# A change to a kernel

A Trainium2 kernel in Tile. Each change is traced through the code before it is run; then its result is given, and at the end why.

## The inputs

From the reference program:

~~~python
D_MODEL = 1024
BATCH = 1
SEQ = 1024
DEPTH = 1
D_MIX = D_MODEL
HEAD_DIM = 64
N_Q_HEADS = (D_MIX // 2) // HEAD_DIM
N_KV_HEADS = 2
Q_PER_KV = N_Q_HEADS // N_KV_HEADS
D_ATTN = N_Q_HEADS * HEAD_DIM
D_KV = N_KV_HEADS * HEAD_DIM
WINDOW = 128
ATTN_BLOCK = 128
ROPE_THETA = 10000.0
D_S5 = D_MIX // 4
S5_GROUP = 16
S5_GROUPS = D_S5 // S5_GROUP
S5_STATE = 64
D_LRU = D_MIX - D_ATTN - D_S5
LRU_HEADS = 4
LRU_HEAD_DIM = D_LRU // LRU_HEADS
LRU_CONV = 4
LRU_C = 8.0
D_IN = D_ATTN + 2 * D_KV + D_S5 + 2 * D_LRU
SPLITS = (D_ATTN, D_ATTN + D_KV, D_ATTN + 2 * D_KV, D_ATTN + 2 * D_KV + D_S5, D_ATTN + 2 * D_KV + D_S5 + D_LRU)
D_FF = ((8 * D_MODEL // 3 + 127) // 128) * 128
FFN_CONV = 3
ALPHA = (2 * DEPTH) ** 0.25
BETA = (8 * DEPTH) ** -0.25
LN_EPS = 1e-5
RMS_EPS = 1e-6
kernel_name = 'hymba_swa_s5_rglru_deepnorm_trunk'
_first_inputs = setup_inputs
_narrow_inputs = setup_inputs
~~~

The reference program's inputs, by name, type and shape:

~~~text
x: float32 [1, 1024, 1024]
w_in: float32 [1, 1024, 1536]
b_in: float32 [1, 1536]
attn_sinks: float32 [1, 8]
s5_a_re: float32 [1, 16, 64]
s5_a_im: float32 [1, 16, 64]
s5_b_re: float32 [1, 16, 64, 16]
s5_b_im: float32 [1, 16, 64, 16]
s5_c_re: float32 [1, 16, 16, 64]
s5_c_im: float32 [1, 16, 16, 64]
s5_d: float32 [1, 256]
s5_log_dt: float32 [1, 16]
s5_glu_w: float32 [1, 256, 256]
s5_glu_b: float32 [1, 256]
lru_conv_w: float32 [1, 4, 256]
lru_conv_b: float32 [1, 256]
lru_wx: float32 [1, 4, 64, 64]
lru_bx: float32 [1, 256]
lru_wa: float32 [1, 4, 64, 64]
lru_ba: float32 [1, 256]
lru_a_param: float32 [1, 256]
mix_norm_g: float32 [1, 1024]
w_out: float32 [1, 1024, 1024]
b_out: float32 [1, 1024]
ln1_g: float32 [1, 1024]
ln1_b: float32 [1, 1024]
ffn_w_gate: float32 [1, 1024, 2816]
ffn_w_up: float32 [1, 1024, 2816]
ffn_conv_w: float32 [1, 3, 2816]
ffn_conv_b: float32 [1, 2816]
ffn_w_down: float32 [1, 2816, 1024]
ln2_g: float32 [1, 1024]
ln2_b: float32 [1, 1024]
~~~

## The kernel

This version passes the check below. Parts that the changes do not touch are left out, as marked.

~~~python
import itertools
import math
from contextlib import contextmanager
from contextlib import ExitStack
import concourse.bass as bass
import concourse.tile as tile
from concourse import mybir
from concourse._compat import with_exitstack
F32 = mybir.dt.float32
F32R = mybir.dt.float32r
I32 = mybir.dt.int32
AF = mybir.ActivationFunctionType
ALU = mybir.AluOpType
MULT, ADD, SUB, MAX, MIN = ALU.mult, ALU.add, ALU.subtract, ALU.max, ALU.min
AHEAD = 1
LAG = (0, 2, 3, 7)
NPRE = 17
ROUND = (0, 4, 1, 2, 5, 3)
NA, MS_BY = 0, "pppp"
WARM = 3
FIRST = ((0, 1), (0, 2), (1, 1), (1, 2), (2, 1), (2, 2), (0, 3))
CUT, SUMS_BY, PARTS_BY = 2, "pvpppvvp", "vvvppvvv"
ORDER = ('xr0', 'xr0', 'xr1', 'gg0', 'xr1', 'gg0', 'k0', 'gg1', 'k0', 'gg1', 'q0', 'q1', 'q0', 'q1', 'v0', 'q3', 'q2', 'q2', 'q3', 'v0')
AGENDA = {
    "ap": (91, 99, 101, 101, 101, 102, 102, 102, 102, 102, 103, 113),
    "q3": (24, 28, 28),
    "ms": (16, 19, 32, 40),
    "raw": (44, 142, 209),
    "q1": (13, 14, 14),
    "q0": (12, 12, 14),
    "zl": (22, 24, 24, 26, 30, 32, 34, 34),
    "w": (21, 40, 41, 48, 83, 83),
    "s5": (2, 2, 4, 4, 6, 6, 6, 9, 9, 11, 12, 12, 13, 29),
    "lru0": (3, 7, 10, 12, 12, 12, 12, 13, 15, 34),
    "xb": (103, 103, 104, 105, 105, 106, 107, 111),
    "v": (20, 26),
    "lru1": (9, 12, 12, 14, 17, 18, 20, 30, 34, 44),
    "q2": (17, 22, 26),
    "k": (10, 10, 11),
    "zi": (24, 30, 30, 34, 38, 40, 42, 42),
    "xp": (111, 111, 111, 112, 115, 116, 117, 118, 118, 119),
}
L = 1024
D = 1024
NK = D // 128
NB = L // 128
NFF = 22
NG = 16
CH = 16
NS = 64
NP = NG // 2
T5 = 8
NC5 = L // T5
ALPHA = 2.0 ** 0.25
LN_EPS = 1e-5
RMS_EPS = 1e-6
MAGIC = 12582912.0
LN2_HI = 0.693359375
LN2_LO = -2.12194440e-4
PI2_1 = 6.28125
PI2_2 = 0.0019340515136718750
PI2_3 = 1.2556659146e-06
ROWS = [("b_in", 12), ("s5_glu_b", 2), ("lru_conv_w", 8), ("lru_conv_b", 2), ("lru_bx", 2), ("lru_ba", 2),
        ("lru_a_param", 2), ("mix_norm_g", 8), ("ln1_g", 8), ("ln1_b", 8), ("ffn_conv_w", 66), ("ffn_conv_b", 22)]
ROW0 = {}
# ... lines 66 to 69 left out
NROWS = _r
class Trunk:
    def __init__(self, ctx, tc, I):
        self.tc, self.nc, self.I = tc, tc.nc, I
        self.wq, self.wraw, self.wpair = [], {}, {}
        self.sq = {}
        self.n_load = self.n_split = self.n_got = 0
        P = lambda name, bufs, **kw: ctx.enter_context(tc.tile_pool(name=name, bufs=bufs, **kw))
        self.cst = P("cst", 1)
        self.sm = P("sm", 1)
        self.s4 = P("s4", 47)
        self.yp = P("yp", 3)
        self.ps_ = P("ps", 8, space=bass.MemoryType.PSUM)
        self.dr = P("dr", 1, space=bass.MemoryType.DRAM)
    def big(self, shape, name, dt=F32):
        return self.s4.tile(shape, dt, tag="s4", name=name)
    def ps(self, shape, name):
        return self.ps_.tile(shape, F32, tag="ps", name=name)
    def small(self, shape, name, dt=F32):
        n = 4
        for s in shape[1:]:
            n *= s
        for lim, bufs in ((64, 64), (512, 12)):
            if n <= lim:
                return self.sm.tile(shape, dt, tag=f"sm{lim}", name=name, bufs=bufs)
        return self.big(shape, name, dt)
    def T(self, out, in_):
        k = in_.shape[0]
        self.nc.tensor.transpose(out, in_, self.ident[:k, :k])
    def col(self, name, i=0):
        j = ROW0[name] + i
        return self.cols[:, j:j + 1]
    def split(self, hi, lo, src, scale=None, e=None):
        nc = self.nc
        e = e or nc.vector
        if scale is None:
            self.hi = nc.scalar.activation(hi, src, AF.Copy)
            e.tensor_tensor(out=lo, in0=src, in1=hi.bitcast(F32), op=SUB)
        else:
            nc.scalar.activation(hi, src, AF.Copy, scale=scale)
            nc.vector.scalar_tensor_tensor(out=lo, in0=src, scalar=scale, in1=hi.bitcast(F32), op0=MULT, op1=SUB)
    @contextmanager
    def after(self, ins):
        if ins is None:
            yield
            return
        bb = self.nc.cur_bb.bb.instructions
        last = bb[-1]
        yield
        bb = self.nc.cur_bb.bb.instructions
        k = next(i for i in reversed(range(len(bb))) if bb[i] is last) + 1
        dep = mybir.DependencyInfo(mybir.DependencyClass.NoSync, mybir.DependencyReason.DATA)
        for i in bb[k:]:
            self.tc.add_manual_dep(i, ins.name, dep, reason="after")
    def mm3(self, out, a, b, first, last, more=False):
        nc = self.nc
        (ah, al), (bh, bl) = a, b
        self.mm = nc.tensor.matmul(out, ah, bh, start=first, stop=False, skip_group_check=more)
        nc.tensor.matmul(out, ah, bl, start=False, stop=False, skip_group_check=more)
        nc.tensor.matmul(out, al, bh, start=False, stop=last, skip_group_check=more)
    def wplan(self, *units):
        self.wq.extend(units)
    def w_cols(self, name, f):
        return self.I[name][f], None
    def w_rows(self, name, kt, scale=None):
        return self.I[name][0, kt * 128:(kt + 1) * 128, :], scale
    def wload(self, n):
        while self.n_load < min(n, len(self.wq)):
            src, _ = self.wq[self.n_load]
            raw = self.big(list(src.shape), "wraw")
            self.nc.sync.dma_start(out=raw, in_=src)
            self.wraw[self.n_load] = raw
            self.n_load += 1
    def wsplit(self, n):
        while self.n_split < min(n, len(self.wq)):
            i = self.n_split
            self.wload(i + 1)
            raw = self.wraw.pop(i)
            sh = list(raw.shape)
            hi, lo = self.big(sh, "whi", F32R), self.big(sh, "wlo", F32R)
            sc = self.wq[i][1]
            self.split(hi, lo, raw, sc and self.col(*sc))
            self.wpair[i] = (hi, lo)
            self.n_split += 1
    def wget(self, ahead=2):
        i = self.n_got
        self.n_got += 1
        self.wsplit(i + 1 + ahead)
        self.wload(self.n_split + 2)
        return self.wpair.pop(i)
    def consts(self):
        nc, I = self.nc, self.I
        c = self.cst.tile([128, 392 + NROWS], F32, name="pack")
        nc.sync.dma_start(out=c, in_=I["pack"])
        self.ident, self.mask = c[:, 0:128], c[:, 128:384]
        self.sinks, self.cols = c[:, 384:392], c[:, 392:392 + NROWS]
        self.ones = self.cst.tile([128, 2], F32, name="ones")
        nc.gpsimd.memset(self.ones, 1.0)
        self.mhalf = self.cst.tile([128, 8], F32, name="mhalf")
        nc.gpsimd.memset(self.mhalf, -0.5)
    def acc_exp(self, out, x, nm):
        nc = self.nc
        v = nc.vector
        sh = list(x.shape)
        t = lambda s, dt=F32: self.small(sh, f"{nm}_{s}", dt)
        xc, n, r, p, e = t("x"), t("n"), t("r"), t("p"), t("e", I32)
        v.tensor_scalar(xc, x, -87.0, 88.0, MAX, MIN)
        v.tensor_scalar(n, xc, 1.4426950408889634, MAGIC, MULT, ADD)
        v.tensor_scalar(n, n, MAGIC, None, SUB)
        v.scalar_tensor_tensor(r, n, -LN2_HI, xc, MULT, ADD)
        v.scalar_tensor_tensor(r, n, -LN2_LO, r, MULT, ADD)
        v.tensor_scalar(p, r, 1.0 / 5040, None, MULT)
        for k in (720, 120, 24, 6, 2, 1):
            v.scalar_tensor_tensor(p, p, 1.0 / k, r, ADD, MULT)
        v.tensor_scalar(e, n, 127.0, 8388608.0, ADD, MULT)
        v.scalar_tensor_tensor(out, p, 1.0, e.bitcast(F32), ADD, MULT)
    def cmul(self, orr, oi, a, b, shape, nm, eng=None, eng2=None):
        e = eng or self.nc.vector
        e2 = eng2 or e
        (ar, ai), (br, bi) = a, b
# ... lines 190 to 195 left out
        e.tensor_tensor(out=t1, in0=ai, in1=bi, op=MULT)
        e.tensor_tensor(out=orr, in0=orr, in1=t1, op=SUB)
        e2.tensor_tensor(out=oi, in0=ar, in1=bi, op=MULT)
        e2.tensor_tensor(out=t2, in0=ai, in1=br, op=MULT)
        e2.tensor_tensor(out=oi, in0=oi, in1=t2, op=ADD)
    def s5_loads(self):
        nc, I = self.nc, self.I
        self.s5p = self.big([128, 536], "s5pack")
        nc.sync.dma_start(out=self.s5p, in_=I["s5_pack"])
        self.s5dd = self.big([2 * CH, NP, CH], "s5dd")
        nc.sync.dma_start(out=self.s5dd, in_=I["s5_dd"])
    def s5(self, ud):
        nc, I = self.nc, self.I
        v, po, S = nc.vector, nc.gpsimd, self.small
        prm = self.s5p[:, 0:24]
        br, bi, Cr, Ci = (self.s5p[:, 24 + i * 128:152 + i * 128].rearrange("p (r c) -> p r c", c=CH) for i in range(4))
# ... lines 212 to 214 left out
        lam_re = S([128, NP], "s5lr")
        v.tensor_scalar(lam_re, a_re, -1e-4, None, MIN)
        ang, n, r = S([128, NP], "s5ang"), S([128, NP], "s5n"), S([128, NP], "s5r")
        v.tensor_tensor(out=ang, in0=dt, in1=lam_im, op=MULT)
        v.tensor_scalar(n, ang, 1.0 / (2 * math.pi), MAGIC, MULT, ADD)
        v.tensor_scalar(n, n, MAGIC, None, SUB)
        v.scalar_tensor_tensor(r, n, -PI2_1, ang, MULT, ADD)
        v.scalar_tensor_tensor(r, n, -PI2_2, r, MULT, ADD)
        v.scalar_tensor_tensor(r, n, -PI2_3, r, MULT, ADD)
        v.tensor_scalar(r, r, math.pi, -math.pi, MIN, MAX)
        x = S([128, NP], "s5x")
        v.tensor_tensor(out=x, in0=dt, in1=lam_re, op=MULT)
        yield
        snh, sn, cs, q = S([128, NP], "s5snh"), S([128, NP], "s5sn"), S([128, NP], "s5cs"), S([128, NP], "s5q")
        nc.scalar.activation(snh, r, AF.Sin, scale=0.5)
        nc.scalar.activation(sn, r, AF.Sin)
        decay = S([128, NP], "s5dec")
# ... lines 232 to 252 left out
        for m in (1, 2, 4):
            sh = [128, NP, m]
            self.cmul(Pr[:, :, m + 1:2 * m + 1], Pi[:, :, m + 1:2 * m + 1],
                      (Pr[:, :, 1:m + 1], Pi[:, :, 1:m + 1]),
                      (Pr[:, :, m:m + 1].to_broadcast(sh), Pi[:, :, m:m + 1].to_broadcast(sh)), sh, f"s5p{m}")
        v.tensor_scalar(nr, Pr[:, :, 1], 1.0, None, SUB)
        v.tensor_tensor(out=cr, in0=nr, in1=lam_re, op=MULT)
        v.tensor_tensor(out=t, in0=Pi[:, :, 1], in1=lam_im, op=MULT)
# ... lines 261 to 263 left out
        v.tensor_tensor(out=t, in0=nr, in1=lam_im, op=MULT)
        v.tensor_tensor(out=ci, in0=ci, in1=t, op=SUB)
        v.tensor_tensor(out=ci, in0=ci, in1=den, op=MULT)
        sh = [128, NP, CH]
        Br, Bi = S(sh, "s5Br"), S(sh, "s5Bi")
        self.cmul(Br, Bi, (br, bi), (cr.unsqueeze(2).to_broadcast(sh), ci.unsqueeze(2).to_broadcast(sh)), sh, "s5bb")
        yield
        sh = [128, NP, T5, CH]
        pw = lambda X, o: X[:, :, o:o + T5].unsqueeze(3).to_broadcast(sh)
        bc = lambda X: X.unsqueeze(2).to_broadcast(sh)
        CAr, CAi = self.big(sh, "s5CAr"), self.big(sh, "s5CAi")
# ... lines 275 to 295 left out
        WT = []
# ... lines 297 to 316 left out
        CA = []
# ... lines 318 to 361 left out
        U, H = self.s5U, []
# ... lines 363 to 392 left out
        dy = self.dr.tile([NG, CH, T5, NC5], F32, name="dy")
        yg = []
        for h in range(2):
            Y = self.big([128, 8, NC5], f"s5Y{h}")
# ... lines 397 to 440 left out
    def s5_bounce(self, h, ud):
        nc = self.nc
        nc.sync.dma_start(out=self.du[h * 8:h * 8 + 8].rearrange("g c j t -> (g c) (j t)"),
                          in_=ud.rearrange("p j t -> p (j t)"))
        Ut = self.big([128, 8, NC5], f"s5U{h}")
        for k in range(T5):
            nc.sync.dma_start(out=Ut[k * CH:(k + 1) * CH],
                              in_=self.du[h * 8:h * 8 + 8, :, T5 - 1 - k, :].rearrange("g c t -> c g t"))
        self.s5U.append(Ut)
# ... lines 450 to 454 left out
            pt = self.ps([128, 4, 128], "xp")
# ... lines 456 to 463 left out
    def quads(self, n):
        return tuple([self.big([128, 2, 512], f"{n}{s}", F32R) for _ in range(4)] for s in "hl")
    def proj_half(self, W, X, hf, nm):
        hi, lo = W
        p = self.ps([128, 512], nm)
        xh, xl = X[hf]
        for k in range(NK):
            j, i = divmod(k, 2)
            self.mm3(p, (hi[:, k, :], lo[:, k, :]), (xh[j][:, i, :], xl[j][:, i, :]), k == 0, k == NK - 1)
        return p
    def in_half(self, W, f, hf, t, func=AF.Identity):
        p = self.proj_half(W, self.X, hf, "pin")
        self.nc.scalar.activation(t[:, hf * 512:(hf + 1) * 512], p, func, bias=self.col("b_in", f))
    def lru_setup(self):
        nc, I = self.nc, self.I
        v, S = nc.vector, self.small
        lw = self.cst.tile([128, 2, 2, 128], F32, name="lw")
# ... lines 481 to 498 left out
        self.lc = self.cst.tile([128, 2], F32, name="lc")
        self.lnc = self.cst.tile([128, 2], F32, name="lnc")
        v.tensor_scalar(self.lc, sp, 4.0, None, MULT)
        v.tensor_scalar(self.lnc, sp, -4.0, None, MULT)
        self.lb = self.cst.tile([128, 4], F32, name="lb")
        self.lh = [self.cst.tile([128, 1], F32, name=f"lh{i}") for i in range(2)]
        j = ROW0["lru_bx"]
        v.tensor_scalar(self.lb, self.cols[:, j:j + 4], 0.5, None, MULT)
    def lru(self, xr, hf):
# ... lines 508 to 511 left out
        T = [{}, {}]
        xcs = []
        def conv(i):
            if i == 0:
                xcs.append(self.big([128, 2, 512], "lxc"))
            xc = xcs[0][:, i]
            cw = lambda k: self.col("lru_conv_w", 2 * k + i)
            v.tensor_scalar(xc, xr[i][:, s], cw(3), self.col("lru_conv_b", i), MULT, ADD)
            for k in (2, 1, 0):
                d = 3 - k
                a = 0 if hf else d
                v.scalar_tensor_tensor(xc[:, a:], xr[i][:, o + a - d:o + 512 - d], cw(k), xc[:, a:], MULT, ADD)
            T[i]["xc"] = xc
        def gates(i):
            xc = T[i]["xc"]
            g = self.big([128, 2, 512], "lg")
            for q, w, b in ((0, self.lw[1], self.lb[:, 2 + i:3 + i]), (1, self.lw[0], self.lb[:, i:i + 1])):
                p = self.ps([128, 512], "lp")
                nc.tensor.matmul(p, w[:, i, :], xc, start=True, stop=True)
                nc.scalar.activation(g[:, q], p, AF.Tanh, scale=0.5, bias=b)
            am = self.big([128, 2, 512], "lam")
            c, n = self.lc[:, i:i + 1], self.lnc[:, i:i + 1]
            nc.scalar.activation(am[:, 0], g[:, 0], AF.Exp, scale=n, bias=n)
            nc.scalar.activation(g[:, 0], g[:, 0], AF.Tanh, scale=c, bias=c)
            nc.scalar.activation(am[:, 1], am[:, 0], AF.Square)
            T[i].update(g=g, am=am)
        def mids(i):
            t = T[i]
            v.scalar_tensor_tensor(t["am"][:, 1], t["am"][:, 1], 1.0, t["g"][:, 0], ADD, MULT)
            v.scalar_tensor_tensor(t["g"][:, 1], t["g"][:, 1], 1.0, t["xc"], ADD, MULT)
# ... lines 542 to 552 left out
        for i in range(2):
            m = T[i]["am"][:, 1]
            nc.scalar.activation(m, m, AF.Sqrt)
            if hf == 0:
                nc.gpsimd.memset(m[:, 0:1], 1.0)
        yield
        for i in range(2):
# ... lines 560 to 572 left out
    def rope0(self, t):
        sw = self.big([128, L], "rsw")
        for q in range(4):
            o = (q ^ 1) * 32
            self.nc.sync.dma_start(out=sw[q * 32:q * 32 + 32, :], in_=t[o:o + 32, :])
        return sw
    def rope1(self, t, sw):
        nc = self.nc
        nc.vector.tensor_tensor(out=t, in0=t, in1=self.cos, op=MULT)
        nc.gpsimd.tensor_tensor(out=sw, in0=sw, in1=self.sin, op=MULT)
        nc.vector.tensor_tensor(out=t, in0=t, in1=sw, op=ADD)
    def halves(self, t, nm):
        hi, lo = self.big([128, L], nm + "h", F32R), self.big([128, L], nm + "l", F32R)
        self.split(hi, lo, t)
        return hi, lo
    def stack_k(self, hl):
        self.kd = []
        for g in range(2):
            ts = [self.big([128, L], f"kd{g}", F32R) for _ in range(2)]
            for t, x in zip(ts, hl):
                for q in range(2):
                    self.nc.sync.dma_start(out=t.bitcast(F32)[q * 64:q * 64 + 64, :],
                                           in_=x.bitcast(F32)[g * 64:g * 64 + 64, :])
            self.kd.append(ts)
    def stack_q(self, hl):
        dma = self.nc.sync.dma_start
        b = self.big([128, L], "qb", F32R)
        h, l, o = (t.bitcast(F32) for t in hl + (b,))
        dma(out=o[0:64, :], in_=h[64:128, :])
        dma(out=o[64:128, :], in_=l[64:128, :])
        dma(out=h[64:128, :], in_=l[0:64, :])
        self.q += [hl[0], b]
    def turn(self, t, nm):
        sw = self.rope0(t)
        yield
        self.rope1(t, sw)
        hl = self.halves(t, nm)
        yield
        (self.stack_k if nm == "k" else self.stack_q)(hl)
        yield
    def v_tok(self, vt, h):
        if h == 0:
            self.v = [[self.big([128, NB, 2, 64], "vtok", F32R) for _ in range(2)] for _ in range(2)]
            for t in self.v[0] + self.v[1]:
                self.nc.gpsimd.memset(t.bitcast(F32)[:, :, 0], 0.0)
        pt = self.ps([128, 4, 128], "vp")
        for i in range(4):
            tb = h * 4 + i
            self.T(pt[:, i, :], vt[:, tb * 128:(tb + 1) * 128])
        for g in range(2):
            self.split(*(x[:, h * 4:h * 4 + 4, 1] for x in self.v[g]), pt[:, :, g * 64:g * 64 + 64])
    def at0(self, u):
        nc = self.nc
        v = nc.vector
        S = self.small
        tb, g = u["u"]
        qs = slice(tb * 128, (tb + 1) * 128)
        s0 = 0 if tb else 128
        k0 = tb * 128 - 128 + s0
        pr = [self.ps([128, 2, 256], f"sc{q}") for q in range(2)]
        for j in range(4):
            for i, k in enumerate(self.kd[g]):
                nc.tensor.matmul(pr[j // 2][:, j % 2, s0:], self.q[4 * g + j][:, qs], k[:, k0:k0 + 256 - s0],
                                 start=i == 0, stop=i == 1)
        sm = self.big([128, 4, 256], "smx")
        mx, dn, es = S([128, 4], "mx"), S([128, 4], "dn"), S([128, 4], "es")
        sk = self.sinks[:, g * 4:g * 4 + 4]
        for hp in range(2):
            for q in range(2):
                j = hp * 2 + q
                v.tensor_tensor_reduce(out=sm[:, j, s0:], in0=pr[hp][:, q, s0:], in1=self.mask[:, s0:], scale=1.0,
                                       scalar=-3.0e38, op0=ADD, op1=MAX, accum_out=mx[:, j:j + 1])
        v.scalar_tensor_tensor(mx, mx, 0.125, sk, MULT, MAX)
        v.tensor_tensor(out=es, in0=sk, in1=mx, op=SUB)
        v.tensor_scalar(mx, mx, -1.0, None, MULT)
        for j in range(4):
            nc.scalar.activation(sm[:, j, s0:], sm[:, j, s0:], AF.Exp, scale=0.125, bias=mx[:, j:j + 1],
                                 accum_out=dn[:, j:j + 1])
        nc.scalar.activation(es, es, AF.Exp)
        v.tensor_tensor(out=dn, in0=dn, in1=es, op=ADD)
        v.reciprocal(dn, dn)
        for j in range(NA):
            nc.scalar.activation(sm[:, j, s0:], sm[:, j, s0:], AF.Copy, scale=dn[:, j:j + 1])
        p = sm[:, NA:, s0:]
        nc.gpsimd.tensor_tensor(out=p, in0=p, in1=dn[:, NA:].unsqueeze(2).to_broadcast([128, 4 - NA, 256 - s0]), op=MULT)
        u.update(sm=sm, cs=(0, 1) if tb else (1,))
    def at1(self, u):
        sm = u.pop("sm")
        pT = u["pT"] = [self.big([128, 2, 4, 128], "pT", F32R) for _ in range(2)]
        for c in u["cs"]:
            pt = self.ps([128, 4, 128], "ptp")
            for j in range(4):
                self.T(pt[:, j, :], sm[:, j, c * 128:(c + 1) * 128])
            self.split(pT[0][:, c], pT[1][:, c], pt)
    def at2(self, u):
        nc, (tb, g), cs = self.nc, u["u"], u["cs"]
        ph, pl = u.pop("pT")
        py = self.ps([128, 2, 128], "py")
        vh, vl = (x[:, tb - 1:tb + 1] if tb else x[:, 0:1] for x in self.v[g])
        mms = [(q, i, v, p[:, c, q::2]) for q in range(2) for i, c in enumerate(cs) for v, p in ((vh, ph), (vh, pl), (vl, ph))]
        for n, (q, i, v, p) in enumerate(mms[6 * len(cs) // 2:-1] + mms[:3 * len(cs)] + mms[-1:]):
            w = v[:, i, 0 if q else 1:].rearrange("p z d -> p (z d)")
            nc.tensor.matmul(py if q else py[0:64], w, p, start=n == 0, stop=n + 1 == len(mms))
        c = slice(tb % 4 * 128, (tb % 4 + 1) * 128)
        hi, lo = (X[2 * g + tb // 4][:, :, c] for X in self.MA)
        nc.scalar.activation(hi, py, AF.Copy)
        nc.vector.tensor_tensor(out=lo, in0=py, in1=hi.bitcast(F32), op=SUB)
        y = self.yp.tile([128, 2, 128], F32, tag="y", name="y")
        nc.scalar.activation(y, py, AF.Square)
        s = self.small([128, 128], "ysq")
        nc.gpsimd.tensor_tensor(out=s, in0=y[:, 0], in1=y[:, 1], op=ADD)
        if g:
            nc.gpsimd.tensor_tensor(out=s, in0=s, in1=self.ss_a.pop(tb), op=ADD)
        self.ss_a[tb] = s
    def at3(self, u):
        nc, (tb, g) = self.nc, u["u"]
        if g:
            p = self.ps([128, 1], "ssp")
            nc.tensor.matmul(p, self.ss_a.pop(tb), self.ones[:, 0:1], start=True, stop=True)
            a = self.small([128, 1], "ssq")
            nc.vector.tensor_scalar(a, p, ALPHA ** 2 / 512, ALPHA ** 2 * RMS_EPS, MULT, ADD)
            self.rsqrt(self.r[0][:, tb:tb + 1], a)
    def sumsq0(self, ys, key):
        sq = self.big([128, 2, 512], "sq")
        for i, y in enumerate(ys):
            self.nc.scalar.activation(sq[:, i], y, AF.Square)
        self.nc.gpsimd.tensor_tensor(out=sq[:, 0], in0=sq[:, 0], in1=sq[:, 1], op=ADD)
        self.sq[key] = sq
    def sumsq1(self, key, n, r):
        nc = self.nc
        sq = self.sq.pop(key)
        p = self.ps([128, 4], "ssp")
        for t in range(4):
            nc.tensor.matmul(p[:, t:t + 1], sq[:, 0, t * 128:(t + 1) * 128], self.ones[:, 0:1], start=True, stop=True)
        a = self.small([128, 4], "ssa")
        nc.vector.tensor_scalar(a, p, ALPHA ** 2 / n, ALPHA ** 2 * RMS_EPS, MULT, ADD)
        self.rsqrt(r, a)
    def rsqrt(self, r, a):
        self.pow(r, a)
        self.newton(r, a)
    def pow(self, r, a):
        self.nc.gpsimd.tensor_tensor(out=r, in0=a, in1=self.mhalf[:, :a.shape[1]], op=ALU.pow)
    def newton(self, r, a):
        v = self.nc.vector
        t = self.small(list(a.shape), "rst")
        if a.shape[1] == 1:
            v.scalar_tensor_tensor(t, r, a, r, MULT, MULT)
        else:
            v.tensor_tensor(out=t, in0=r, in1=a, op=MULT)
            v.tensor_tensor(out=t, in0=t, in1=r, op=MULT)
        v.tensor_scalar(t, t, -0.5, 1.5, MULT, ADD)
        v.tensor_tensor(out=r, in0=r, in1=t, op=MULT)
    def bcast(self, name):
        t = self.big([128, D], name)
        self.nc.sync.dma_start(out=t, in_=self.I[name].to_broadcast([128, D]))
        return t
    def z_load(self, tb):
        z = self.big([128, D], f"z{tb}")
        self.nc.sync.dma_start(out=z, in_=self.I["x"][0, tb * 128:(tb + 1) * 128, :])
        self.z.append(z)
    def z_init(self, tb):
        z = self.z[tb]
        self.nc.gpsimd.tensor_tensor(out=z, in0=z, in1=self.bo, op=ADD)
    def out_group(self, kts, W, M, r, tb):
        nc = self.nc
        mh, ml = M
        c = slice(tb % 4 * 128, (tb % 4 + 1) * 128)
        for h in range(2):
            s = slice(h * 512, (h + 1) * 512)
            p = self.ps([128, 512], "po")
            for i, kt in enumerate(kts):
                j, e = 2 * (kt // 2 % 2) + tb // 4, kt % 2
                self.mm3(p, (mh[j][:, e, c], ml[j][:, e, c]), (W[i][0][:, s], W[i][1][:, s]), i == 0, i == len(kts) - 1)
            nc.vector.scalar_tensor_tensor(self.z[tb][:, s], p, r[:, tb:tb + 1], self.z[tb][:, s], MULT, ADD)
    def ln_stats(self, bn, eps, sqrt=False):
        v, S = self.nc.vector, self.small
        mv, r = S([128, 2], "mv"), S([128, 1], "rs")
        v.bn_aggr(mv, bn)
        a = S([128, 1], "lna")
        v.tensor_scalar(a, mv[:, 1:2], eps, None, ADD)
        if sqrt:
            self.nc.scalar.activation(r, a, AF.Sqrt)
            v.reciprocal(r, r)
        else:
            self.pow(r, a)
        return mv, a, r
    def x1_block(self, tb):
        nc = self.nc
        po = nc.gpsimd
        h, src = tb // 4, self.z[tb]
        nc.sync.dma_start(out=self.x1d[tb], in_=src)
# ... lines 764 to 770 left out
        for q in range(2):
            pt = self.ps([128, 4, 128], "xp")
            for i in range(4):
                k = q * 4 + i
                self.T(pt[:, i, :], src[:, k * 128:(k + 1) * 128])
            for j in range(2):
                f = self.F[q, h][j][:, c]
                for i in range(2):
                    k = q * 4 + 2 * j + i
                    nc.scalar.activation(f[:, i, :], pt[:, 2 * j + i, :], AF.Identity, scale=self.col("ln1_g", k),
                                         bias=self.col("ln1_b", k))
                if (q, h) != (0, 1):
                    hi, lo = (X[j][:, c] for X in self.B["b", q, h])
                    nc.scalar.activation(hi, f, AF.Copy)
                    po.tensor_tensor(out=lo, in0=f, in1=hi.bitcast(F32), op=SUB)
    def x1_blocks(self):
        for tb in range(NB):
            self.x1_block(tb)
            yield
    def t_blocks(self):
        cs = (0, CUT), (CUT, 4)
        eng = {"v": self.nc.vector, "p": self.nc.gpsimd}
        for i, c in enumerate(cs):
            for j, t in enumerate((1, 3, 2, 4)):
                self.x1_sums(t, c, eng[SUMS_BY[4 * i + j]])
            yield
        for i, t in enumerate((2, 1, 3, 4)):
            for j, c in enumerate(cs):
                self.x1_parts(t, c, eng[PARTS_BY[2 * i + j]])
                yield
    def raw_steps(self):
        while True:
            self.raws(self.n_raw + 1)
            yield
    def part_steps(self):
        while True:
            self.a_parts(self.n_part + 1)
            yield
    def x1_sums(self, n, c, e):
        a, b, o = {1: ((0, 1), (0, 0), (0, 0)), 2: ((1, 1), (0, 0), (1, 1)), 3: ((1, 1), (0, 1), (0, 1)),
                   4: ((1, 0), (1, 1), (1, 0))}[n]
        for j in range(2):
            a_, b_, o_ = (self.F[k][j][:, c[0]:c[1]] for k in (a, b, o))
            e.tensor_tensor(out=o_, in0=a_, in1=b_, op=SUB)
    def x1_parts(self, n, c, e):
        k = {1: (0, 0), 2: (1, 1), 3: (0, 1), 4: (1, 0)}[n]
        if ("t", n) not in self.B:
            self.B["t", n] = tuple([self.big([128, 4, 2, 128], f"xt{n}", F32R) for _ in range(2)] for _ in range(2))
        for j in range(2):
            hi, lo = (X[j][:, c[0]:c[1]] for X in self.B["t", n])
            src = self.F[k][j][:, c[0]:c[1]]
            self.nc.scalar.activation(hi, src, AF.Copy)
            e.tensor_tensor(out=lo, in0=src, in1=hi.bitcast(F32), op=SUB)
    def a_sums(self, n):
        po = self.nc.gpsimd
        (a11, a12), (a21, a22) = ((w[:, 0:4, :], w[:, 4:8, :]) for w in self.raw[n])
        s12, s34 = self.big([128, 2, 4, 128], "s12"), self.big([128, 2, 4, 128], "s34")
        s1, s2, s3, s4 = s12[:, 0], s12[:, 1], s34[:, 0], s34[:, 1]
        po.tensor_tensor(out=s1, in0=a21, in1=a22, op=ADD)
        po.tensor_tensor(out=s2, in0=s1, in1=a11, op=SUB)
        po.tensor_tensor(out=s3, in0=a11, in1=a21, op=SUB)
        po.tensor_tensor(out=s4, in0=a12, in1=s2, op=SUB)
        return {1: s1, 2: s2, 3: s3, 4: s4}
    A_OF = {1: ("a", 0, 0), 2: ("a", 0, 1), 3: ("s", 4), 4: ("a", 1, 1), 5: ("s", 1), 6: ("s", 2), 7: ("s", 3)}
    B_OF = {1: ("b", 0, 0), 2: ("b", 1, 0), 3: ("b", 1, 1), 4: ("t", 4), 5: ("t", 1), 6: ("t", 2), 7: ("t", 3)}
    def plan_ffn(self):
        order = list(FIRST)
        for n in range(NFF):
            order += [(n + (p == 0), p or 1) for p in (6, 2, 5, 7, 0, 3, 4)
                      if (n + (p == 0), p or 1) not in FIRST and (p or n + 1 < NFF)]
        self.prods, self.parts, self.raw, self.ssum, self.F, self.B = order, {}, {}, {}, {}, {}
        self.n_raw = self.n_part = 0
        self.GF = GF = [(0, 1)] + [tuple(range(i, i + 4)) for i in range(2, NFF, 4)]
        self.x1d = self.dr.tile([NB, 128, D], F32, name="x1d")
        self.hd = [self.dr.tile([128, L], F32, name=f"hd{f}") for f in range(NFF)]
    def raws(self, n):
        while self.n_raw < min(n, NFF):
            i = self.n_raw
            name = ("ffn_w_gate", "ffn_w_up")[i % 2]
            self.raw[i] = [self.big([128, NK, 128], f"raw{j}") for j in range(2)]
            for j in range(2):
                self.nc.sync.dma_start(out=self.raw[i][j], in_=self.I[name][i // 2 * 2 + j])
            self.n_raw += 1
    def a_parts(self, n):
        while self.n_part < min(n, len(self.prods)):
            s, p = self.prods[self.n_part]
            self.raws(s + 1)
            k = self.A_OF[p]
            if k[0] == "a":
                src = self.raw[s][k[1]][:, 4 * k[2]:4 * k[2] + 4, :]
            else:
                if s not in self.ssum:
                    self.ssum[s] = self.a_sums(s)
                src = self.ssum[s][k[1]]
            t = self.big([128, 2, 4, 128], "apart", F32R)
            self.split(t[:, 0], t[:, 1], src)
            self.parts[s, p] = t
            self.n_part += 1
    def product(self, s, p, ps, first):
        t = self.parts.pop((s, p))
        bh, bl = self.B[self.B_OF[p]]
        for k in range(4):
            j, i = divmod(k, 2)
            self.mm3(ps, (t[:, 0, k, :], t[:, 1, k, :]), (bh[j][:, :, i, :], bl[j][:, :, i, :]),
                     first and k == 0, k == 3, not first)
    def gate_up(self, i, S):
        nc = self.nc
        v = nc.vector
        s, p = self.prods[i]
        t = S.setdefault(s, {})
        apart = s < 3
        half = lambda n: t.setdefault(n, self.big([128, 2, 512], f"fo{n}"))
        add = lambda o, a, b: v.tensor_tensor(out=o, in0=a, in1=b, op=ADD)
        copy = lambda o, a: nc.scalar.activation(o, a, AF.Copy)
        early = p == 3 and 6 not in t
        if p in (1, 2, 7) or early:
            ps = self.ps([128, 512], "pg")
            first = True
        elif p == 6:
            ps, first = (self.ps([128, 512], "pg"), True) if apart else (t["T"], False)
        else:
            ps, first = t["Q" if p == 4 else "T"], False
        self.product(s, p, ps, first)
        if p == 1:
            copy(half("a")[:, 0], ps)
            if not apart:
                t["T"] = ps
        elif p == 2:
            add(ps, t["a"][:, 0], ps)
            self.gate_up_out(s, S, 0, 0, ps)
        elif p == 6:
            t[6], t["T"] = True, ps
            if apart:
                add(t["a"][:, 1], t["a"][:, 0], ps)
            else:
                copy(t["a"][:, 1], ps)
        elif p == 5:
            if apart:
                add(half("b")[:, 0], t["a"][:, 0], ps)
            else:
                copy(half("b")[:, 0], ps)
            if "p3" in t:
                c = t["p3"]
                nc.gpsimd.tensor_tensor(out=c, in0=c, in1=t["b"][:, 0], op=ADD)
                self.gate_up_out(s, S, 0, 1, c)
        elif p == 7:
            t["Q"] = ps
            add(t["b"][:, 1], t["b"][:, 0], ps)
            self.gate_up_out(s, S, 1, 1, t["b"][:, 1])
        elif p == 4:
            add(ps, t["a"][:, 1], ps)
            self.gate_up_out(s, S, 1, 0, ps)
        elif early:
            t["p3"] = self.big([128, 512], "fop")
            copy(t["p3"], ps)
        else:
            if apart:
                add(ps, t["a"][:, 0], ps)
            self.gate_up_out(s, S, 0, 1, ps)
    def gate_up_out(self, s, S, j, hf, x):
        nc = self.nc
        t = S[s - s % 2]
        one = slice(hf * 512, hf * 512 + 512)
        if s % 2 == 0:
            if ("c", j) not in t:
                t["c", j] = self.big([128, L], f"fc{j}")
                t["tail", j] = self.small([128, 2], "tail")
            if hf and ("done", j) not in t:
                t["wait", j] = x
                return
            self.conv(s + j, x, t["c", j], t["tail", j], hf)
            if hf == 0:
                t["done", j] = True
                if ("wait", j) in t:
                    self.conv(s + j, t.pop(("wait", j)), t["c", j], t["tail", j], 1)
        else:
            c = t["c", j]
            e = nc.gpsimd if j and hf else nc.vector
            e.tensor_tensor(out=c[:, one], in0=c[:, one], in1=x, op=MULT)
            t["n", j] = t.get(("n", j), 0) + 1
            if t["n", j] == 2:
                nc.sync.dma_start(out=self.hd[s - 1 + j], in_=c)
    def conv(self, f, g, c, tail, hf):
        nc = self.nc
        v = nc.vector
        o = hf * 512
        cw = lambda k: self.col("ffn_conv_w", NFF * k + f)
        nc.scalar.activation(c[:, o:o + 512], g, AF.Identity, scale=cw(2), bias=self.col("ffn_conv_b", f))
        if hf:
            for k, i, d in ((1, 1, 0), (0, 0, 0), (0, 1, 1)):
                x = c[:, o + d:o + d + 1]
                nc.scalar.activation(x, tail[:, i:i + 1], AF.Identity, scale=cw(k), bias=x)
        else:
            nc.scalar.activation(tail, g[:, 510:512], AF.Copy)
        for k in (1, 0):
            d = 2 - k
            v.scalar_tensor_tensor(c[:, o + d:o + 512], g[:, 0:512 - d], cw(k), c[:, o + d:o + 512], MULT, ADD)
        nc.scalar.activation(c[:, o:o + 512], c[:, o:o + 512], AF.Silu)
    D_ORDER = (1, 7, 6, 2, 5, 3, 4)
    def plan_down(self):
        self.GD = ((0, 1, 2), (3, 4, 5), (6, 7, 8))
        self.ditems = [(g, p, f) for g in range(len(self.GD)) for p in self.D_ORDER for f in self.GD[g]]
        self.draw, self.dsum, self.dparts = {}, {}, {}
        self.n_dp = 0
    def d_load(self, f, i):
        o = 2 * f + i
        for n, src in (("h", self.hd[o]), ("d", self.I["ffn_w_down"][0, o * 128:(o + 1) * 128, :])):
            if (n, f, i) not in self.draw:
                t = self.draw[n, f, i] = self.big([128, L], f"{n}{i}")
                self.nc.sync.dma_start(out=t, in_=src)
    def d_sums(self, f):
        if f in self.dsum:
            return
        po = self.nc.gpsimd
        self.d_load(f, 0)
        self.d_load(f, 1)
# ... lines 987 to 990 left out
        po.tensor_tensor(out=s[:, one], in0=h1[:, two], in1=h2[:, two], op=ADD)
        e.tensor_tensor(out=t[:, one], in0=d1[:, two], in1=d1[:, one], op=SUB)
        po.tensor_tensor(out=h1[:, two], in0=h1[:, one], in1=h1[:, two], op=SUB)
        e.tensor_tensor(out=d1[:, two], in0=d2[:, two], in1=d1[:, two], op=SUB)
    def d_parts(self, n):
        po = self.nc.gpsimd
        one, two = slice(0, 512), slice(512, 1024)
        sub = lambda o, a, b: po.tensor_tensor(out=o, in0=a, in1=b, op=SUB)
        while self.n_dp < min(n, len(self.ditems)):
            g, p, f = self.ditems[self.n_dp]
# ... lines 1001 to 1021 left out
            if p == 7:
                del R["h", f, 0], R["d", f, 0]
            elif p == 6:
                sub(s[:, two], raw("h", 1)[:, one], s[:, two])
                sub(t[:, two], raw("d", 1)[:, one], t[:, two])
            elif p == 3:
                del R["d", f, 1]
            elif p == 4:
                del R["h", f, 1], self.dsum[f]
            self.n_dp += 1
    def d_product(self, i, ps):
        g, p, f = self.ditems[i]
        a, b = self.dparts.pop((p, f))
        fs = self.GD[g]
        for c in range(4):
            s = slice(c * 128, (c + 1) * 128)
            self.mm3(ps[c], (a[:, 0, s], a[:, 1, s]), (b[:, 0], b[:, 1]), f == fs[0], f == fs[-1])
# ... lines 1039 to 1057 left out
        add = lambda o, a, e=nc.gpsimd: e.tensor_tensor(out=o, in0=o, in1=a, op=ADD)
# ... lines 1059 to 1095 left out
    def x1_load(self, tb):
        self.z[tb] = self.big([128, D], f"z{tb}")
        self.nc.sync.dma_start(out=self.z[tb], in_=self.x1d[tb])
    def down(self, H, W, tb, s):
        nc = self.nc
        c = slice(tb * 128, (tb + 1) * 128)
        p = self.ps([128, s.stop - s.start], "pd")
        for i in range(len(H)):
            self.mm3(p, (H[i][0][:, c], H[i][1][:, c]), (W[i][0][:, s], W[i][1][:, s]), i == 0, i == len(H) - 1)
        nc.vector.tensor_tensor(out=self.z[tb][:, s], in0=p, in1=self.z[tb][:, s], op=ADD)
    def run(self, out):
        self.mixers()
        self.ffn(out)
    def mixers(self):
# ... lines 1110 to 1115 left out
        self.r = [self.cst.tile([128, NB], F32, name=f"r{n}") for n in "asl"]
# ... lines 1117 to 1123 left out
        W = [tuple(self.big([128, NK, 128], f"u{n}{h}", F32R) for n in "hl") for h in range(2)]
        def load_x(hf, *qs):
            for q in qs:
                t = xs[hf, q] = self.big([128, 2, 512], "xin")
                for i in ((0, 1), (1, 2)) if (hf, q) == (0, 0) else ((0, 2),):
                    nc.sync.dma_start(out=t[:, i[0]:i[1]], in_=I["x_t"][hf, :, 2 * q + i[0]:2 * q + i[1], :])
        def load_w(h, a, b):
            if a == 0:
                ws[h] = self.big([128, NK, 128], "uraw")
            return nc.sync.dma_start(out=ws[h][:, a:b], in_=I["w_in"][6 + h][:, a:b])
        def split_x(hf, q):
            t, (hi, lo) = xs.pop((hf, q)), self.X[hf]
            for i in ((0, 1), (1, 2)) if (hf, q) == (0, 0) else ((0, 2),):
                self.split(*(x[:, i[0]:i[1]] for x in (hi[q], lo[q], t)))
        def split_w(h, a, b):
            self.split(*(x[:, a:b] for x in W[h] + (ws[h],)))
        first = load_w(0, 0, 2)
# ... lines 1141 to 1152 left out
        self.du = self.dr.tile([NG, CH, T5, NC5], F32, name="du")
        self.s5U = []
        def u_out(h, hf, p):
            nc.scalar.activation(ud[h][:, :, hf * 64:hf * 64 + 64], p.rearrange("p (c j) -> p j c", j=T5),
                                 AF.Identity, bias=self.col("b_in", 6 + h))
        def u_half(h, hf):
            u_out(h, hf, self.proj_half(W[h], self.X, hf, "pud"))
# ... lines 1160 to 1184 left out
        W = None
# ... lines 1186 to 1211 left out
        def turn(nm, i):
            yield from self.turn(done.pop((nm, i)), nm)
        def values():
            self.v_tok(at["v", 0], 0)
            yield
            self.v_tok(done.pop(("v", 0)), 1)
            yield
        def ms_split():
            MS.extend(self.quads("ms"))
            for m in range(4):
                y = (self.ys5 + self.gg)[m]
                for h in range(2):
                    j = m // 2 * 2 + h
                    self.split(MS[0][j][:, m % 2, :], MS[1][j][:, m % 2, :], y[:, h * 512:(h + 1) * 512],
                               e=nc.gpsimd if MS_BY[m] == "p" else None)
                yield
        def z_load():
            self.bo = self.bcast("b_out")
            nc.scalar.activation(self.bo, self.bo, AF.Copy, scale=1.0 / ALPHA)
            for tb in range(NB):
                self.z_load(tb)
                yield
        def z_init():
            for tb in range(NB):
                self.z_init(tb)
                yield
            del self.bo
        def w_out():
            for kts, n in (((4, 5), 1), ((6, 7), 2)):
                W = [self.wget(1), self.wget(0)]
                fill.extend((kts, W, MS, r[n], tb) for tb in range(NB))
                yield
            for i in range(4):
                self.wsplit(self.n_got + i + 1)
                yield
        gens = {"s5": gs5, "lru0": self.lru(xr, 0), "lru1": self.lru(xr, 1), "k": turn("k", 0),
                "v": values(), "q0": turn("q", 0), "q1": turn("q", 1), "q2": turn("q", 2), "q3": turn("q", 3),
                "xb": self.x1_blocks(), "raw": self.raw_steps(), "xp": self.t_blocks(), "ap": self.part_steps(),
                "zl": z_load(), "zi": z_init(), "ms": ms_split(), "w": w_out()}
        def side(t):
            with self.after(self.mm.ins):
                for n, g in gens.items():
                    for _ in range(AGENDA[n].count(t)):
                        next(g, None)
        self.side = side
        for j in range(NPRE):
# ... lines 1258 to 1261 left out
        for i in range(len(units) + LAG[-1]):
            for k in ROUND:
                if k < 4 and 0 <= i - LAG[k] < len(units):
                    stages[k](units[i - LAG[k]])
                elif k == 4 and i:
                    side(16 + 2 * i)
                elif k == 5 and NPRE + i < len(steps):
                    project(NPRE + i)
                elif k == 5 and fill:
                    self.out_group(*fill.pop(0))
        while fill:
            self.out_group(*fill.pop(0))
        Wa = [self.wget(0) for _ in range(4)]
        for tb in range(NB):
            self.out_group((0, 1, 2, 3), Wa, MA, r[0], tb)
            z = self.z[tb]
            bn = self.small([128, 2, 6], "st")
            for h in range(2):
                nc.vector.bn_stats(bn[:, h], z[:, h * 512:(h + 1) * 512])
            mv, a, rs = self.ln_stats(bn, LN_EPS / ALPHA ** 2)
            self.newton(rs, a)
            nc.vector.tensor_scalar(z, z, mv[:, 0:1], rs, SUB, MULT)
            side(100 + tb)
    def ffn(self, out):
        nc = self.nc
        S = {}
        n = len(self.prods)
        self.plan_down()
        res = self.x1_res()
        fl = range(2 * len(self.GD) * 3, NFF)
        srcs = [s for f in fl for s in (self.hd[f], self.I["ffn_w_down"][0, f * 128:(f + 1) * 128, :])]
        self.wq, self.n_load, self.n_split, self.n_got = [(s, None) for s in srcs], 0, 0, 0
        for i in range(n):
            self.a_parts(i + (1 if i < 8 else 4))
            self.gate_up(i, S)
            self.side(110 + i)
            self.raws(self.prods[min(i + 9, n - 1)][0] + 1)
            if i >= n // 3:
                next(res, None)
            if i == n - 7:
                self.d_load(0, 0)
                self.d_load(0, 1)
            if i == n - 6:
                self.d_load(1, 0)
                self.d_load(2, 0)
            if i == n - 5:
                self.d_load(1, 1)
                self.d_load(2, 1)
            if i >= n - 3:
                self.d_parts(i - n + 4)
            if n - 5 <= i < n - 2:
                self.d_sums(i - n + 5)
        self.z, self.acc = {}, {}
        nd, last = len(self.ditems), len(self.GD) - 1
        for i, (g, p, f) in enumerate(self.ditems):
            fs = self.GD[g]
            k = self.D_ORDER.index(p)
            if f == fs[0]:
                ps = [self.ps([128, 512], "pd") for _ in range(4)]
            self.d_parts(i + 4)
            self.d_product(i, ps)
            j = fs.index(f)
            if g < last:
# ... lines 1325 to 1351 left out
        HW = [self.wget(0) for _ in range(8)]
        st = {}
        def norm(tb):
# ... lines 1355 to 1359 left out
            o = self.big([128, D], "o")
            for h, e in enumerate((nc.gpsimd if tb == NB - 3 else nc.vector, nc.gpsimd)):
                s = slice(h * 512, (h + 1) * 512)
                nc.scalar.activation(z[:, s], z[:, s], AF.Identity, scale=r, bias=m)
                e.tensor_tensor(out=z[:, s], in0=z[:, s], in1=g2[:, s], op=MULT)
                e.tensor_tensor(out=o[:, s], in0=z[:, s], in1=b2[:, s], op=ADD)
# ... lines 1366 to 1370 left out
        for tb in range(NB):
# ... lines 1372 to 1374 left out
            for h, s in enumerate(cs):
                self.down(HW[0::2], HW[1::2], tb, s)
                nc.vector.bn_stats(bn[:, h], z[:, s])
                if h == 0 and tb:
                    with self.after(self.mm.ins):
                        norm(tb - 1)
            st[tb] = self.ln_stats(bn, LN_EPS, True)
        mv, a, r = st[tb]
        for s in hs:
            nc.vector.scalar_tensor_tensor(z[:, s], z[:, s], mv[:, 0:1], g2[:, s], SUB, MULT)
        self.newton(r, a)
        o = self.big([128, D], "o")
# ... lines 1387 to 1389 left out
@with_exitstack
def trunk_kernel(ctx: ExitStack, tc: tile.TileContext, ins, out):
    Trunk(ctx, tc, ins).run(out)
def lay_out(inputs):
    import numpy as np
# ... lines 1395 to 1399 left out
    d = qi + 128 - si
    mask = np.where((d >= 0) & (d < 128), 0.0, -1.0e30).astype(f32)
    g = {n: np.asarray(inputs[n]) for n in _INS}
    cols = np.concatenate([g[n].reshape(-1, 128) for n, _ in ROWS]).T
    sinks = np.broadcast_to(g["attn_sinks"], (128, 8))
    pair = lambda a: a.reshape(NP, 128, -1).transpose(1, 0, 2)
    ldt = np.repeat(g["s5_log_dt"][0], NS).reshape(NP, 128).T
# ... lines 1407 to 1422 left out
    out.update({
# ... lines 1424 to 1427 left out
        "cos": np.tile(cos, (4, 1)), "sin": np.concatenate([-sin, sin, -sin, sin]),
    })
    return {n: np.ascontiguousarray(a) for n, a in out.items()}
_INS = ['x', 'w_in', 'b_in', 'attn_sinks', 's5_a_re', 's5_a_im', 's5_b_re', 's5_b_im', 's5_c_re', 's5_c_im',
# ... lines 1432 to 1434 left out
_OUTS = [((1, 1024, 1024), 'float32')]
def kernel(**inputs):
# ... lines 1437 to 1442 left out
    arrays, ins, outs = {}, {}, []
    for name, a in lay_out(inputs).items():
        arrays[f"in_{name}_dram"] = a
        ins[name] = nc.dram_tensor(f"in_{name}_dram", a.shape, _mybir.dt.from_np(a.dtype), kind="ExternalInput").ap()
    for i, (shape, dtype) in enumerate(_OUTS):
        dt = _mybir.dt.from_np(_np.dtype(dtype))
        outs.append(nc.dram_tensor(f"out_{i}_dram", shape, dt, kind="ExternalOutput").ap())
# ... lines 1450 to 1455 left out
~~~

## The check

Each version is built for the chip and then run in the instruction-level simulator with its race detector on. The run must end, and the outputs must be finite and agree with the reference within bounds. A version can fail by a data race, a semaphore race, a deadlock, NaN or inf, wrong values, a read of memory that it has not written, or a refusal by the build. The simulator fills memory that was never written with NaN and refuses most reads of bytes that still belong to an earlier tile. Tile gives a tile its slot at its first write; tiles of one tag take their slots in the order in which the code first writes them, while other ready work may be reordered; a deadlock over slots is found when the kernel is built.

## Change 1, to the kernel above

~~~diff
--- before.py
+++ after.py
@@ -16,9 +16,9 @@
 LAG = (0, 2, 3, 7)
 NPRE = 17
 ROUND = (0, 4, 1, 2, 5, 3)
-NA, MS_BY = 0, "pppp"
+MS_BY = "pppp"
 WARM = 3
-FIRST = ((0, 1), (0, 2), (1, 1), (1, 2), (2, 1), (2, 2), (0, 3))
+FIRST = ((0, 1), (0, 2), (1, 1), (1, 2), (2, 1), (2, 2), (0, 3), (0, 6), (1, 6), (0, 5), (1, 5), (0, 7), (0, 4), (1, 7), (1, 3), (1, 4))
 CUT, SUMS_BY, PARTS_BY = 2, "pvpppvvp", "vvvppvvv"
 ORDER = ('xr0', 'xr0', 'xr1', 'gg0', 'xr1', 'gg0', 'k0', 'gg1', 'k0', 'gg1', 'q0', 'q1', 'q0', 'q1', 'v0', 'q3', 'q2', 'q2', 'q3', 'v0')
 AGENDA = {
@@ -38,7 +38,7 @@
     "q2": (17, 22, 26),
     "k": (10, 10, 11),
     "zi": (24, 30, 30, 34, 38, 40, 42, 42),
-    "xp": (111, 111, 111, 112, 115, 116, 117, 118, 118, 119),
+    "xp": (111, 111, 111, 112, 114, 115, 117, 118, 119, 120),
 }
 L = 1024
 D = 1024
@@ -162,7 +162,9 @@
         c = self.cst.tile([128, 392 + NROWS], F32, name="pack")
         nc.sync.dma_start(out=c, in_=I["pack"])
         self.ident, self.mask = c[:, 0:128], c[:, 128:384]
-        self.sinks, self.cols = c[:, 384:392], c[:, 392:392 + NROWS]
+        self.cols = c[:, 392:392 + NROWS]
+        self.nsinks = self.cst.tile([128, 8], F32, name="nsinks")
+        nc.gpsimd.tensor_scalar(self.nsinks, c[:, 384:392], -1.0, None, MULT)
         self.ones = self.cst.tile([128, 2], F32, name="ones")
         nc.gpsimd.memset(self.ones, 1.0)
         self.mhalf = self.cst.tile([128, 8], F32, name="mhalf")
@@ -635,26 +637,21 @@
                 nc.tensor.matmul(pr[j // 2][:, j % 2, s0:], self.q[4 * g + j][:, qs], k[:, k0:k0 + 256 - s0],
                                  start=i == 0, stop=i == 1)
         sm = self.big([128, 4, 256], "smx")
-        mx, dn, es = S([128, 4], "mx"), S([128, 4], "dn"), S([128, 4], "es")
-        sk = self.sinks[:, g * 4:g * 4 + 4]
-        for hp in range(2):
-            for q in range(2):
-                j = hp * 2 + q
-                v.tensor_tensor_reduce(out=sm[:, j, s0:], in0=pr[hp][:, q, s0:], in1=self.mask[:, s0:], scale=1.0,
-                                       scalar=-3.0e38, op0=ADD, op1=MAX, accum_out=mx[:, j:j + 1])
-        v.scalar_tensor_tensor(mx, mx, 0.125, sk, MULT, MAX)
-        v.tensor_tensor(out=es, in0=sk, in1=mx, op=SUB)
-        v.tensor_scalar(mx, mx, -1.0, None, MULT)
+        mx, dn = S([128, 4], "mx"), S([128, 4], "dn")
+        k1 = max(s0, 1)
+        sk = self.nsinks[:, g * 4:g * 4 + 4]
+        nc.scalar.activation(sm[:, :, k1 - 1:k1], sk.unsqueeze(2), AF.Copy)
         for j in range(4):
-            nc.scalar.activation(sm[:, j, s0:], sm[:, j, s0:], AF.Exp, scale=0.125, bias=mx[:, j:j + 1],
+            v.tensor_tensor_reduce(out=sm[:, j, k1:], in0=pr[j // 2][:, j % 2, k1:], in1=self.mask[:, k1:], scale=-0.125,
+                                   scalar=sk[:, j:j + 1], op0=ADD, op1=MIN, accum_out=mx[:, j:j + 1])
+        for j in range(4):
+            nc.scalar.activation(sm[:, j, k1 - 1:], sm[:, j, k1 - 1:], AF.Exp, scale=-1.0, bias=mx[:, j:j + 1],
                                  accum_out=dn[:, j:j + 1])
-        nc.scalar.activation(es, es, AF.Exp)
-        v.tensor_tensor(out=dn, in0=dn, in1=es, op=ADD)
         v.reciprocal(dn, dn)
-        for j in range(NA):
-            nc.scalar.activation(sm[:, j, s0:], sm[:, j, s0:], AF.Copy, scale=dn[:, j:j + 1])
-        p = sm[:, NA:, s0:]
-        nc.gpsimd.tensor_tensor(out=p, in0=p, in1=dn[:, NA:].unsqueeze(2).to_broadcast([128, 4 - NA, 256 - s0]), op=MULT)
+        p = sm[:, :, s0:]
+        if not s0:
+            nc.gpsimd.memset(sm[:, :, 0:1], 0.0)
+        nc.gpsimd.tensor_tensor(out=p, in0=p, in1=dn.unsqueeze(2).to_broadcast([128, 4, 256 - s0]), op=MULT)
         u.update(sm=sm, cs=(0, 1) if tb else (1,))
     def at1(self, u):
         sm = u.pop("sm")
@@ -835,7 +832,7 @@
     B_OF = {1: ("b", 0, 0), 2: ("b", 1, 0), 3: ("b", 1, 1), 4: ("t", 4), 5: ("t", 1), 6: ("t", 2), 7: ("t", 3)}
     def plan_ffn(self):
         order = list(FIRST)
-        for n in range(NFF):
+        for n in range(2, NFF):
             order += [(n + (p == 0), p or 1) for p in (6, 2, 5, 7, 0, 3, 4)
                       if (n + (p == 0), p or 1) not in FIRST and (p or n + 1 < NFF)]
         self.prods, self.parts, self.raw, self.ssum, self.F, self.B = order, {}, {}, {}, {}, {}
@@ -878,7 +875,6 @@
         v = nc.vector
         s, p = self.prods[i]
         t = S.setdefault(s, {})
-        apart = s < 3
         half = lambda n: t.setdefault(n, self.big([128, 2, 512], f"fo{n}"))
         add = lambda o, a, b: v.tensor_tensor(out=o, in0=a, in1=b, op=ADD)
         copy = lambda o, a: nc.scalar.activation(o, a, AF.Copy)
@@ -886,29 +882,20 @@
         if p in (1, 2, 7) or early:
             ps = self.ps([128, 512], "pg")
             first = True
-        elif p == 6:
-            ps, first = (self.ps([128, 512], "pg"), True) if apart else (t["T"], False)
         else:
             ps, first = t["Q" if p == 4 else "T"], False
         self.product(s, p, ps, first)
         if p == 1:
             copy(half("a")[:, 0], ps)
-            if not apart:
-                t["T"] = ps
+            t["T"] = ps
         elif p == 2:
             add(ps, t["a"][:, 0], ps)
             self.gate_up_out(s, S, 0, 0, ps)
         elif p == 6:
-            t[6], t["T"] = True, ps
-            if apart:
-                add(t["a"][:, 1], t["a"][:, 0], ps)
-            else:
-                copy(t["a"][:, 1], ps)
+            t[6] = True
+            copy(t["a"][:, 1], ps)
         elif p == 5:
-            if apart:
-                add(half("b")[:, 0], t["a"][:, 0], ps)
-            else:
-                copy(half("b")[:, 0], ps)
+            copy(half("b")[:, 0], ps)
             if "p3" in t:
                 c = t["p3"]
                 nc.gpsimd.tensor_tensor(out=c, in0=c, in1=t["b"][:, 0], op=ADD)
@@ -924,8 +911,6 @@
             t["p3"] = self.big([128, 512], "fop")
             copy(t["p3"], ps)
         else:
-            if apart:
-                add(ps, t["a"][:, 0], ps)
             self.gate_up_out(s, S, 0, 1, ps)
     def gate_up_out(self, s, S, j, hf, x):
         nc = self.nc
@@ -1297,7 +1282,8 @@
             self.side(110 + i)
             self.raws(self.prods[min(i + 9, n - 1)][0] + 1)
             if i >= n // 3:
-                next(res, None)
+                with self.after(self.mm.ins):
+                    next(res, None)
             if i == n - 7:
                 self.d_load(0, 0)
                 self.d_load(0, 1)
~~~

### Trace

**1. The hunks.**
- Constants: `NA` goes. `FIRST` grows from 7 to 16 products. `xp` keeps ten entries at new times.
- `consts`: `sinks` is replaced by `nsinks`, a [128, 8] tile in `cst`.
- `at0`: the sink enters as a column of `sm`. The reduce uses scale -0.125, an initial value taken from a [128,1] operand, and MIN. `es` goes.
- `plan_ffn`: the loop starts at 2.
- `gate_up`: `apart` goes, so s = 0, 1, 2 also accumulate in the `T` bank.
- `ffn`: `next(res, None)` moves inside `self.after(self.mm.ins)`.

**2. Is the product list complete?** `FIRST` holds (0,1..7) and (1,1..7), seven each, plus (2,1) and (2,2), which is 16. At n=2 the loop adds (2,6), (2,5), (2,7), (3,1), (2,3), (2,4): 6. n=3..20 add 7 each: 126. n=21 omits p=0 and adds 6. The total 16+6+126+6 = 154 = 22*7. No product is lost or doubled.

**3. Is every `B` operand written before its product?** `side(110 + i)` follows `gate_up(i)`. `xp` gives both sums and the first part of t2 at 111 and the rest at 112; t1 at 114 and 115; t3 at 117 and 118; t4 at 119 and 120. The first p=6 is i=7, the first p=5 is i=9, the first p=7 is i=11 (0,7), and the first p=4 is i=12 (0,4). t4 is complete after i=10. `x1_block(7)` runs at 111, before the sums of the same side since `xb` precedes `xp` in `gens`, and (0,3) reads ("b",1,1) at i=6. Everything is written in time.

**4. The sums for s=0.** i=0: T=P1, a0=P1. i=1: P2+a0 goes out as (0,0). i=6: `early` holds because `6 not in t`, so P3 gets its own bank and is copied to `p3`. i=7: T=P1+P6 and a1=T. i=9: T=P1+P6+P5, b0=T, and p3+b0 goes out as (0,1). i=11: Q=P7, b1=b0+P7. i=12: Q=P7+P4, plus a1. These equal the old sums, where a0 was added outside the bank.
For s=1, i=14 finds `6` in t, so P3 joins T: P1+P6+P5+P3. Dropping the extra `add` is right, because P1 is now inside T. s=2 does the same at i=20.

**5. Accumulation bits.** Could another `start=True` clear T's bits? Each `pg` tile owns a whole 2 KiB bank, and two live tiles never share one. A ScalarE read changes no bits, as the Trainium skill's PSUM page states, so the later `start=False` matmuls add. Banks held at most: T0, T1, T2 and a transient at i=6; T1, T2, Q0 or Q1 and a transient at i=11..15. The two `xp` tiles of block 7 come at i=1. Eight banks cover this.

**6. Gate before multiply.** For s=0, j=0 hf=1 is convolved at i=9, after ("done",0) at i=1. (0,7) leaves ("wait",1), and (0,4) at i=12 runs both convolutions. (1,2) needs c0's first half: i=1 precedes i=3. (1,7) at i=13 needs c1's second half: done at i=12. (1,3) at i=14 needs c0's second half: done at i=9. (1,4) needs c1's first half: done at i=12. Each j reaches count 2 once and stores `hd`. The Pool multiply for j=hf=1 takes `t["b"][:, 1]`, which is SBUF.

**7. Slots of `s4` before the ffn.** At 103 the ninth part by the printed `side` times is now (1,6) and calls `a_sums(1)`, two more tiles. Live then: Wa 8, MA j=1,3 4, z 6, parts 8, raw 5, ssum 2, F 4, b 8 = 45. s12 and s34 make 47; raw1[0] is then free, and the part makes 47 again. Block 4 wants more than 47 both before and after the change; its writes wait for the releases of Wa and MA by `out_group` for tb 6 and 7. Those need only PSUM and small tiles, with at most four `xp` banks held. No cycle follows. Some lines of `x1_block` are left out.

**8. Slots in the ffn.** Entry: F 8, b 12, z7 1, parts 9, raw 4, ssum 4 = 38. After i=1: minus two parts, plus fo a and c0, minus z7, plus four t2 tiles = 41. After i=2: 39, as F(1,1) is free. After i=3, with part (0,5) in and s12 of 0 out: 38. After i=4 with t1: 42. After i=5: 40. i=6 keeps 40. After i=7 with t3: 43. At i=8 parts (1,5) and (0,7) enter while s12_1 and s34_0 leave, a peak near 44, then 40. After i=9 with t4: 43. After i=10 with raw3: 44. i=11: 43. i=12: 41. i=13: about 41. From there the order is the old steady one. 47 is not reached.

**9. The `cst` space.** `s4` 192512, `sm` 4096+6144, `yp` 3072 make 205824. `cst`: pack (392+142)*4 = 2136, lw 2048, and about 200 in small tiles: about 4.4 KB. That is near 210.2 KB of about 212,800 bytes, and `nsinks` adds 32. It fits, hidden `cst` tiles aside.

**10. Is column 0 free for the sink?** For tb>0, s0=0 and k1=1. The mask keeps 0 <= qi+128-si < 128; at si=0 the distance is at least 128 for every query, so that key is always masked. Skipping it loses nothing. For tb=0, k1=128 and the sink goes to column 127, outside `p = sm[:, :, 128:]`. The Exp reads from k1-1: its first column comes from the ACT copy, the rest from the reduce. No unwritten byte is read.

**11. The softmax.** With out = scale*(in0+in1), `sm` = -0.125(s+mask) and `mx` = min(-sink, ...) = -max. Exp gives exp(0.125(s+mask)-max), and the sink column exp(sink-max), so `accum_out` already holds the old dn+es. Masked entries are 1.25e29 before Exp and 0 after. Were scale applied to in0 alone, -1e30 would win the MIN and the values would be wrong. The old call had scale=1.0 and cannot tell the two apart. The Trainium skill does not say which, nor whether the initial value may be a [128,1] operand here. This stays open.

**12. The zeroed column.** For s0=0, Pool's `memset(sm[:, :, 0:1], 0.0)` follows the Exp by a tracked dependency. The Pool multiply follows; each core works on its own 16 partitions, so no core reads another's bytes. at1 then transposes a zero for key 0, as before. The copy's shapes, [128,4,1] on both sides, agree.

**13. `nsinks`.** Pool's multiply by -1.0 reads the DMA'd pack in SBUF and writes SBUF. Its readers in `at0` are ordered by tile tracking. No printed line still reads `self.sinks` or `NA`.

**14. `after` around `res`.** `self.mm` is the first matmul of the latest `mm3`, already issued, so every added edge points backward. An exhausted generator leaves `bb[k:]` empty. `x1_res` is left out, but edges to an earlier matmul cannot close a cycle by themselves, without a wait for a slot.

**15. Weighing.** Schedule, banks, slots and algebra close. The riskiest new access is the `tensor_tensor_reduce` with `scalar=sk[:, j:j + 1]` and scale -0.125. If scale covers the sum, `scale=-1.0, bias=mx[:, j:j + 1]` in the Exp closes it. For the sink column the closing line is `k1 = max(s0, 1)` with the mask's `d < 128`. The forecast is a pass, with wrong values or a build refusal at that reduce as the main remaining risks.

Verdict before the run: it passes the check (chance of passing: 80 in 100).

### Result

The version passed the check. It also gave the right result on a Trainium2 chip.

## Why change 1 passed

A near version read memory that it had not written, or went out of bounds:

~~~text
RuntimeError: Attempt to read data for sbuf tensor fc1_4054 (id: 576) accessed memory that's potentially conflicting with
  - s12_3336 (line 85, id: 494)
~~~

From that version to this one:

~~~diff
--- before.py
+++ after.py
@@ -19,5 +19,5 @@
 MS_BY = "pppp"
 WARM = 3
-FIRST = ((0, 1), (0, 2), (1, 1), (1, 2), (2, 1), (2, 2), (0, 3), (0, 6), (1, 6), (0, 5), (1, 5), (0, 7), (1, 7), (1, 3), (0, 4), (1, 4))
+FIRST = ((0, 1), (0, 2), (1, 1), (1, 2), (2, 1), (2, 2), (0, 3), (0, 6), (1, 6), (0, 5), (1, 5), (0, 7), (0, 4), (1, 7), (1, 3), (1, 4))
 CUT, SUMS_BY, PARTS_BY = 2, "pvpppvvp", "vvvppvvv"
 ORDER = ('xr0', 'xr0', 'xr1', 'gg0', 'xr1', 'gg0', 'k0', 'gg1', 'k0', 'gg1', 'q0', 'q1', 'q0', 'q1', 'v0', 'q3', 'q2', 'q2', 'q3', 'v0')
@@ -39,5 +39,5 @@
     "k": (10, 10, 11),
     "zi": (24, 30, 30, 34, 38, 40, 42, 42),
-    "xp": (111, 111, 111, 112, 115, 116, 118, 119, 121, 122),
+    "xp": (111, 111, 111, 112, 114, 115, 117, 118, 119, 120),
 }
 L = 1024
~~~

The fragile place is the second half of `fc1`, now that the products of s=0 and s=1 are interleaved. Product (0,7) only stores its result: `if hf and ("done", j) not in t:` puts it in `t["wait", j]` and returns. Both halves of `t["c", 1]` are first written by `conv` when (0,4) arrives. Product (1,7) then runs `e.tensor_tensor(out=c[:, one], in0=c[:, one], in1=x, op=MULT)` on that half.

The near version's `FIRST` placed (1,7) at i=12 and (0,4) at i=14. The multiply was therefore written before any conv had filled `fc1`, and its bytes still belonged to `s12`. The message names that tile pair. The reader is this multiply, on Pool because `j and hf` holds: no other printed read of `fc1` comes before its conv. The rule comes from the check: the simulator refuses most reads of bytes that still belong to an earlier tile.

Here (0,4) is at i=12 and (1,7) at i=13, so Tile sees an ordinary write then read. The earlier (0,4) also needs the `t4` operands sooner. The near version's `xp` wrote their last part in `side(122)`, after the product at i=12. The new times 119 and 120 finish them after i=10. Keeping the near version's `xp` with the new order was not run. The simulator and the chip run both passed.

The trace in hindsight. The forecast was right. Step 6 decided it: "(1,7) at i=13 needs c1's second half: done at i=12", which is exactly the order the near version lacked. Step 3 closed the companion risk, `t4` complete after i=10. Steps 7 and 8 rest partly on `x1_block`, whose tiles are partly left out, so their totals cannot be fully confirmed; step 7's statement that block 4 wants more than 47 slots is of that kind. Step 14 rests on `x1_res`, left out. The result settles step 11: the build accepts `scalar=sk[:, j:j + 1]`, and the scale covers the masked sum, since otherwise -1e30 would win the MIN and spoil the values.

To carry over. When products are reordered and one result is parked until a partner arrives, check for each multiply that the partner that triggers the tile's first write comes earlier in the list, and that the partner's own operands are finished by its new position.
